# A change to a kernel

A Trainium2 kernel in Tile for eight cores. Each change is traced through the code before it is run; then its result is given, and at the end why.

## The inputs

From the reference program:

~~~python
D_MODEL = 1024
BATCH = 1
SEQ = 256
DEPTH = 2
EPS = 1e-6
SB_HEADS = 8
SB_HEAD_DIM = D_MODEL // 16
SB_WIDTH = SB_HEADS * SB_HEAD_DIM
SB_BLOCK = 128
GLA_HEADS = 4
GLA_DV = D_MODEL // 8
GLA_DK = GLA_DV // 2
GLA_KW = GLA_HEADS * GLA_DK
GLA_VW = GLA_HEADS * GLA_DV
GLA_GATE_RANK = 16
GLA_GATE_NORM = 16.0
GLA_CHUNK = 64
AB_SPLITS = [SB_WIDTH, 2 * SB_WIDTH, 3 * SB_WIDTH,
             3 * SB_WIDTH + GLA_KW, 3 * SB_WIDTH + 2 * GLA_KW,
             3 * SB_WIDTH + 2 * GLA_KW + GLA_VW,
             3 * SB_WIDTH + 2 * GLA_KW + 2 * GLA_VW]
AB_IN = 3 * SB_WIDTH + 2 * GLA_KW + 2 * GLA_VW + GLA_GATE_RANK
AB_MIX = SB_WIDTH + GLA_VW
SGU_WIDTH = 2 * D_MODEL
SGU_GROUPS = 8
SGU_GROUP_DIM = SGU_WIDTH // SGU_GROUPS
SGU_CHUNK = 128
PEER_HEADS = 8
PEER_TOPK = 16
N_KEYS = 128
N_EXPERTS = N_KEYS * N_KEYS
PEER_QDIM = 256
PEER_QHALF = PEER_QDIM // 2
PEER_TOKEN_BLOCK = 128
kernel_name = "hybrid_sb_gla_sgu_peer"
_drawn_inputs = setup_float32
def setup_float32(seed: int = 0) -> dict:
    key = jax.random.key(0)
    ks = jax.random.split(key, 20)
    n_even = (DEPTH + 1) // 2
    n_odd = DEPTH // 2
    nrm = jax.random.normal
    f32 = jnp.float32
    return {
        "x": nrm(ks[0], (BATCH, SEQ, D_MODEL), f32),
        "norm_mix": 1.0 + 0.02 * nrm(ks[1], (DEPTH, D_MODEL), f32),
        "norm_ffn": 1.0 + 0.02 * nrm(ks[2], (DEPTH, D_MODEL), f32),
        "ab_w_in": nrm(ks[3], (n_even, D_MODEL, AB_IN), f32) * D_MODEL ** -0.5,
        "ab_w_alpha2": nrm(ks[4], (n_even, GLA_GATE_RANK, GLA_KW), f32) * GLA_GATE_RANK ** -0.5,
        "ab_b_alpha2": 0.1 * nrm(ks[5], (n_even, GLA_KW), f32),
        "ab_gla_norm": 1.0 + 0.02 * nrm(ks[6], (n_even, GLA_VW), f32),
        "ab_w_out": nrm(ks[7], (n_even, AB_MIX, D_MODEL), f32) * AB_MIX ** -0.5,
        "c_w_in": nrm(ks[8], (n_odd, D_MODEL, 2 * SGU_WIDTH), f32) * D_MODEL ** -0.5,
        "c_v_norm": 1.0 + 0.02 * nrm(ks[9], (n_odd, SGU_WIDTH), f32),
        "c_w_spatial": nrm(ks[10], (n_odd, SGU_GROUPS, SGU_CHUNK, SGU_CHUNK), f32) * SGU_CHUNK ** -0.5,
        "c_b_spatial": 1.0 + 0.02 * nrm(ks[11], (n_odd, SGU_GROUPS, SGU_CHUNK), f32),
        "c_w_out": nrm(ks[12], (n_odd, SGU_WIDTH, D_MODEL), f32) * SGU_WIDTH ** -0.5,
        "peer_w_q": nrm(ks[13], (DEPTH, D_MODEL, PEER_HEADS * PEER_QDIM), f32) * D_MODEL ** -0.5,
        "peer_subkeys": nrm(ks[14], (DEPTH, PEER_HEADS, 2, N_KEYS, PEER_QHALF), f32) * PEER_QHALF ** -0.5,
        "peer_u": nrm(ks[15], (DEPTH, N_EXPERTS, D_MODEL), f32) * D_MODEL ** -0.5,
        "peer_v": nrm(ks[16], (DEPTH, N_EXPERTS, D_MODEL), f32) * PEER_HEADS ** -0.5,
        "final_norm": 1.0 + 0.02 * nrm(ks[17], (D_MODEL,), f32),
    }
def setup_float32(seed=0):
    import zlib
    import numpy as np
    out = dict(_drawn_inputs(seed))
    spreads = {}
    factors = {}
    for name, (base, spread) in spreads.items():
        noise = np.random.default_rng([zlib.crc32(name.encode()), seed]).standard_normal(out[name].shape)
        drawn = base * np.exp(spread * noise) if base else spread * noise
        out[name] = __import__('jax').numpy.asarray(drawn.astype(out[name].dtype))
    for name, factor in factors.items():
        out[name] = (out[name] * factor).astype(out[name].dtype)
    return out
def setup_inputs():
    return {k: jnp.asarray(v).astype(jnp.bfloat16) for k, v in setup_float32(0).items()}
~~~

## The kernel

This version passes the check below. Parts that the changes do not touch are left out, as marked.

~~~python
import concourse.bass as bass
import concourse.tile as tile
from concourse import mybir
ALL = ("core_a", "core_b", "hbm")
F32 = mybir.dt.float32
BF = mybir.dt.bfloat16
U16 = mybir.dt.uint16
U32 = mybir.dt.uint32
I32 = mybir.dt.int32
AF = mybir.ActivationFunctionType
OP = mybir.AluOpType
AX = mybir.AxisListType
GROUPS = [list(range(8))]
EPS = 1e-6
NEG = -3.0e38
def input_shard_spec():
    quad = ("core_a", "core_b")
    return {
        "peer_w_q": (None, None, ALL),
        "peer_subkeys": (None, ALL, None, None, None),
        "peer_u": (None, ALL, None),
        "peer_v": (None, ALL, None),
# ... lines 23 to 32 left out
PMASK = 0xFFFFFF00
FR = mybir.dt.float32r
def kernel(tc, ins, outs):
    nc = tc.nc
    out = outs[0]
    pid = nc.sync.partition_id()
    from contextlib import ExitStack
    with ExitStack() as ctx:
        cp = ctx.enter_context(tc.sbuf_pool(name="const", bufs=1))
        wk = ctx.enter_context(tc.sbuf_pool(name="work", bufs=1))
        up = ctx.enter_context(tc.sbuf_pool(name="ustage", bufs=4))
        utp = ctx.enter_context(tc.sbuf_pool(name="ut", bufs=16))
        vp = ctx.enter_context(tc.sbuf_pool(name="v", bufs=16))
        ps = ctx.enter_context(tc.psum_pool(name="ps", bufs=4))
        pt = ctx.enter_context(tc.psum_pool(name="pt", bufs=2))
        py = ctx.enter_context(tc.psum_pool(name="py", bufs=2))
        def psum(shape, dt=F32):
            return ps.tile(shape, dt, name="pg")
        def lnexp():
            nc.scalar.preload_act_table_set("natural_log_exp_and_others")
        lnexp()
        xt = wk.tile([128, 2, 1024], BF, name="yrecv")
# ... lines 55 to 57 left out
        winb = wk.tile([128, 8, 576], BF, name="winb")
        win = cp.tile([128, 8, 576], FR, name="win")
# ... lines 60 to 77 left out
        gst = cp.tile([40, 128], BF, name="gst")
# ... lines 79 to 81 left out
        wal = cp.tile([16, 64], BF, name="wal")
        nc.scalar.dma_start(out=wal[:], in_=ins["ab_w_alpha2"][0])
        vec = cp.tile([128, 4], BF, name="vec")
# ... lines 85 to 89 left out
        xot = cp.tile([128, 2, 128], BF, name="xot")
        nc.sync.dma_start(out=xot[:], in_=xsrc[:, :, bass.ds(pid * 128, 128)])
        wo = cp.tile([128, 8, 128], BF, name="wo")
        nc.sync.dma_start(out=wo[0:64], in_=ins["ab_w_out"][0, 0:512, :].rearrange("(r p) c -> p r c", p=64))
        nc.sync.dma_start(out=wo[64:128], in_=ins["ab_w_out"][0, 512:1024, :].rearrange("(r p) c -> p r c", p=64))
        def load_route(l):
            sk = wk.tile([128, 2, 128], BF, name="sk")
            nc.sync.dma_start(out=sk[:], in_=ins["peer_subkeys"][l, 0].rearrange("h n d -> n h d"))
            wqb = wk.tile([128, 8, 256], BF, name="wqb")
            nc.sync.dma_start(out=wqb[:], in_=ins["peer_w_q"][l].rearrange("(j p) c -> p j c", p=128))
            return sk, wqb
        ident = cp.tile([128, 128], BF, name="ident")
        nc.gpsimd.memset(ident[:], 0.0)
        nc.gpsimd.affine_select(out=ident[:], in_=ident[:], compare_op=OP.not_equal, fill=1.0, base=0,
                                pattern=[[-1, 128]], channel_multiplier=1)
        ones = cp.tile([128, 128], BF, name="ones")
        nc.vector.memset(ones[:], 1.0)
        onesr = cp.tile([128, 128], FR, name="onesr")
        nc.vector.tensor_copy(onesr[:], ones[:])
        onesd = cp.tile([128, 128], BF, name="onesd")
        nc.vector.memset(onesd[:], 1.0 / 1024.0)
        onesv = cp.tile([128, 128], BF, name="onesv")
        nc.vector.memset(onesv[:], 1.0 / 128.0)
        tri = cp.tile([128, 128], BF, name="tri")
        nc.gpsimd.affine_select(out=tri[:], in_=ones[:], compare_op=OP.is_ge, fill=0.0, base=0,
                                pattern=[[-1, 128]], channel_multiplier=1)
        negm = cp.tile([128, 384], BF, name="negm")
# ... lines 117 to 120 left out
        biasm = cp.tile([128, 128], BF, name="biasm")
# ... lines 122 to 124 left out
        cmf = cp.tile([128, 128], BF, name="cmf")
# ... lines 126 to 128 left out
        cmask = cp.tile([128, 2, 128], U16, name="cmask")
        for i in range(2):
            nc.vector.tensor_copy(cmask[:, i], cmf[:])
        epst = cp.tile([128, 1], F32, name="epst")
        nc.vector.memset(epst[:], EPS)
        scT = wk.tile([128, 2, 128], BF, name="scT")
        nc.vector.memset(scT[:], 0.0)
        k2 = wk.tile([128, 3, 64], BF, name="k2")
        nc.vector.memset(k2[:], 0.0)
        gp = pt.tile([128, 1024], BF, name="tr")
        nc.tensor.transpose(gp[:, 0:40], gst[:], ident[0:40, 0:40])
        gains = cp.tile([128, 40], F32, name="gains")
        nc.vector.tensor_copy(gains[:], gp[:, 0:40])
        vecf = cp.tile([128, 4], F32, name="vecf")
        nc.vector.tensor_copy(vecf[:], vec[:])
        def rstd_from(dst, src, scale):
            nc.scalar.activation(dst, src, AF.Ln, bias=epst[0:dst.shape[0], 0:1], scale=scale)
            nc.scalar.activation(dst, dst, AF.Exp, scale=-0.5)
        ss = wk.tile([128, 2], F32, name="ss")
        ta = wk.tile([128, 4, 256], F32, name="o1")
        tb = wk.tile([128, 4, 256], F32, name="o2")
        td = wk.tile([128, 4, 256], F32, name="sq")
        te = wk.tile([128, 1024], F32, name="ws", bufs=2)
# ... lines 152 to 159 left out
        junk = wk.tile([128, 1024], BF, name="ws", bufs=2)
        rs0 = wk.tile([128, 2], F32, name="rs0")
        xg = wk.tile([128, 8, 256], FR, name="xall")
# ... lines 163 to 165 left out
        for i in range(2):
            tp = pt.tile([128, 1024], BF, name="tr")
            for j in range(8):
                nc.tensor.transpose(tp[:, j * 128:(j + 1) * 128], xt[:, i, j * 128:(j + 1) * 128], ident[:])
            nc.vector.tensor_tensor(xg[:, :, i * 128:(i + 1) * 128], tp[:].rearrange("p (j t) -> p j t", j=8),
                                    gains[:, 0:8].unsqueeze(2).to_broadcast([128, 8, 128]), OP.mult)
        diag = wk.tile([128, 2, 128], FR, name="wr", bufs=2)
        for i in range(2):
            nc.vector.tensor_scalar(diag[:, i], ident[:], rs0[:, i:i + 1], None, OP.mult)
        rbp = py.tile([128, 256], F32, name="yp")
        nc.tensor.matmul(rbp[:], lhsT=onesr[:], rhs=diag[:].rearrange("p i t -> p (i t)"), start=True, stop=True)
        rb0 = wk.tile([128, 256], F32, name="rstd")
        nc.scalar.activation(rb0[:], rbp[:], AF.Copy)
        xo_ps = pt.tile([128, 1024], BF, name="tr")
        for i in range(2):
            nc.tensor.transpose(xo_ps[:, i * 128:(i + 1) * 128], xot[:, i], ident[:])
        xown = cp.tile([128, 256], FR, name="xown")
# ... lines 183 to 195 left out
        H = slice(64, 128)
        qT = wk.tile([128, 256], BF, name="qT")
        kT = wk.tile([128, 256], BF, name="kT")
        alr = wk.tile([16, 256], BF, name="alr")
# ... lines 200 to 210 left out
        vtok = wk.tile([128, 2, 192], BF, name="vtok")
        for i in range(2):
            nc.scalar.activation(vtok[:, i], pV[:, i, 64:256], AF.Copy, scale=rs0[:, i:i + 1])
        laps = pt.tile([128, 256], F32, name="tr")
# ... lines 215 to 227 left out
        k2T = wk.tile([128, 256], BF, name="k2T")
        nc.vector.tensor_tensor(qT[H], qn[H], eb[H], OP.mult)
        nc.vector.tensor_tensor(kT[H], kn[H], en[H], OP.mult)
        nc.vector.tensor_tensor(k2T[H], kn[H], kd[H], OP.mult)
        zp = psum([128, 384])
        nc.tensor.matmul(zp[:, 0:256], lhsT=kT[0:64, 0:128], rhs=qT[0:64, :], start=True, stop=True)
        nc.tensor.matmul(zp[:, 256:384], lhsT=kT[0:64, 128:256], rhs=qT[0:64, 128:256], start=True, stop=True)
        nc.scalar.activation(za[:], zp[:], AF.Abs)
        nc.scalar.activation(za[:], za[:], AF.Exp, scale=-1.0)
        nc.scalar.activation(za[:], za[:], AF.Ln, bias=1.0)
        nc.vector.scalar_tensor_tensor(za[:], zp[:], 0.0, za[:], OP.max, OP.add)
        nls = wk.tile([128, 384], BF, name="nls")
# ... lines 240 to 248 left out
        at = wk.tile([128, 384], BF, name="at")
        nc.scalar.activation(at[:], sp[:], AF.Exp)
        mixT = wk.tile([128, 256], BF, name="mixT")
        osb = py.tile([128, 256], F32, name="yp")
        nc.tensor.matmul(osb[0:64, :], lhsT=vtok[:, 0, 0:64], rhs=at[:, 0:256], start=True, stop=False)
        nc.tensor.matmul(osb[0:64, 128:256], lhsT=vtok[:, 1, 0:64], rhs=at[:, 256:384], start=False, stop=True)
        nc.vector.tensor_copy(mixT[0:64], osb[0:64])
        gsc = psum([128, 2, 128])
# ... lines 257 to 260 left out
        k2p = pt.tile([128, 1024], BF, name="tr")
# ... lines 262 to 269 left out
        Sb = wk.tile([128, 3, 128], BF, name="Sb")
# ... lines 271 to 282 left out
        osq = wk.tile([128, 256], BF, name="osq")
        nc.scalar.activation(osq[:], og[:], AF.Square)
        msq = pt.tile([128, 256], F32, name="tr")
# ... lines 286 to 294 left out
        nc.vector.scalar_tensor_tensor(mixT[H], og[H], vecf[H, 1:2], eg[H], OP.mult, OP.mult)
        def allgather(dst, src, pattern="R p f -> S p R f"):
            with tc.collective(replica_groups=GROUPS, shared_outs=[dst], sems=1) as cc:
                (recv,) = cc.sems
                inc = cc.remote_dma_broadcast_einops(dst, src, remote_sem=recv, repeat=pattern)
                cc.wait_inc(recv, inc, acquire=[dst])
        def alltoall(dst, src, pattern="R p S f -> S p R f"):
            with tc.collective(replica_groups=GROUPS, shared_outs=[dst], sems=1) as cc:
                (recv,) = cc.sems
                inc = cc.remote_dma_broadcast_einops(dst, src, remote_sem=recv, rearrange=pattern)
                cc.wait_inc(recv, inc, acquire=[dst])
        def share():
            xall = wk.tile([128, 8, 256], FR, name="xall")
            allgather(xall[:], xown[:])
            return xall
        def stats(xall):
            sq = wk.tile([128, 8, 256], BF, name="sq")
            for k in range(4):
                nc.scalar.activation(sq[:, 2 * k:2 * k + 2], xall[:, 2 * k:2 * k + 2], AF.Square)
            mt = pt.tile([128, 2], F32, name="tr")
            for i in range(2):
                for j in range(8):
                    nc.tensor.matmul(mt[:, i:i + 1], lhsT=sq[:, j, i * 128:(i + 1) * 128], rhs=onesd[:, 0:1],
                                     start=j == 0, stop=j == 7)
            rt = wk.tile([128, 2], F32, name="rt")
            rstd_from(rt[:], mt[:], 1.0)
            mp = py.tile([128, 256], F32, name="yp")
            for j in range(8):
                nc.tensor.matmul(mp[:], lhsT=onesd[:], rhs=sq[:, j], start=j == 0, stop=j == 7)
            rb = wk.tile([128, 256], F32, name="rstd")
            rstd_from(rb[:], mp[:], 1.0)
            return rt, rb
        mixall = wk.tile([128, 8, 256], BF, name="hT")
        allgather(mixall[:], mixT[:])
        op_ = psum([128, 256])
        for r in range(8):
            nc.tensor.matmul(op_[:], lhsT=wo[:, r], rhs=mixall[:, r], start=r == 0, stop=r == 7)
        nc.vector.tensor_tensor(xown[:], xown[:], op_[:], OP.add)
        iota = cp.tile([128, 128], U32, name="iota")
        nc.gpsimd.iota(iota[:], pattern=[[1, 128]], base=0, channel_multiplier=0)
        code = cp.tile([128, 112], U32, name="code")
        nc.gpsimd.iota(code[:, 0:64], pattern=[[1, 64]], base=0, channel_multiplier=0)
        nc.gpsimd.iota(code[:, 64:112], pattern=[[16, 12], [1, 4]], base=64, channel_multiplier=0)
        iota16 = cp.tile([128, 16, 16], BF, name="iota16")
        nc.gpsimd.iota(iota16[:], pattern=[[1, 16], [0, 16]], base=0, channel_multiplier=0,
                       allow_small_or_imprecise_dtypes=True)
        iotar = cp.tile([128, 128, 16], BF, name="iotar")
        nc.gpsimd.iota(iotar[:], pattern=[[1, 128], [0, 16]], base=0, channel_multiplier=0,
                       allow_small_or_imprecise_dtypes=True)
        uT, vt = [{}, {}], [{}, {}]
        def load_uv(l, i):
            ut = up.tile([128, 1024], BF, name="u")
            nc.sync.dma_start(out=ut[:], in_=ins["peer_u"][l, i * 128:(i + 1) * 128, :])
            tp = pt.tile([128, 1024], BF, name="tr")
            for j in range(8):
                nc.tensor.transpose(tp[:, j * 128:(j + 1) * 128], ut[:, j * 128:(j + 1) * 128], ident[:])
            t = utp.tile([128, 8, 128], BF, name="uT")
            nc.scalar.activation(t[:], tp[:].rearrange("p (j e) -> p j e", j=8), AF.Copy)
            uT[l][i] = t
        def load_v(l, i):
            t = vp.tile([128, 1024], BF, name="v")
            nc.sync.dma_start(out=t[:], in_=ins["peer_v"][l, i * 128:(i + 1) * 128, :])
            vt[l][i] = t
        def route_weights(l, raw):
            sk, wqb = raw
            tp = pt.tile([128, 1024], BF, name="tr")
            for h in range(2):
                nc.tensor.transpose(tp[:, h * 128:(h + 1) * 128], sk[:, h], ident[:])
            skT = wk.tile([128, 256], FR, name="skT")
            nc.vector.tensor_copy(skT[:], tp[:, 0:256])
            wq = wk.tile([128, 8, 256], FR, name="wq")
            for j in range(8):
                nc.scalar.activation(wq[:, j], wqb[:, j], AF.Copy, scale=gains[:, 16 + 8 * l + j:17 + 8 * l + j])
            return skT, wq
        def peer(l, xall, skT, wq, mid=None):
            qp = psum([128, 2, 256])
            for f in range(2):
                for j in range(8):
                    nc.tensor.matmul(qp[:, f], lhsT=wq[:, j, f * 128:(f + 1) * 128], rhs=xall[:, j], start=j == 0, stop=j == 7)
            qb = wk.tile([128, 2, 256], FR, name="qb")
            nc.vector.tensor_copy(qb[:], qp[:])
            emb = wk.tile([128, 2, 2, 128], F32, name="o1")
            val = wk.tile([128, 2, 2, 16], F32, name="val")
            rep = wk.tile([128, 2, 2, 128], F32, name="o2")
            for i in range(2):
# ... lines 380 to 383 left out
                nc.vector.scalar_tensor_tensor(emb[:, i].bitcast(U32), scv.bitcast(U32), U8MASK,
                                               iota[:].unsqueeze(1).to_broadcast([128, 2, 128]),
                                               OP.bitwise_and, OP.bitwise_or)
            rt, rb = stats(xall)
            h = wk.tile([128, 8, 256], BF, name="hT")
            xgb = wk.tile([128, 8, 256], BF, name="ysend")
            nc.gpsimd.tensor_tensor(xgb[:], xall[:],
                                    gains[:, 16 + 8 * l:24 + 8 * l].unsqueeze(2).to_broadcast([128, 8, 256]), OP.mult)
            nc.gpsimd.tensor_tensor(h[:], xgb[:], rb[:].unsqueeze(1).to_broadcast([128, 8, 256]), OP.mult)
# ... lines 393 to 398 left out
            cand = wk.tile([128, 2, 112], F32, name="cand")
            crep = wk.tile([128, 2, 112], F32, name="crep")
            best = wk.tile([128, 2, 16], F32, name="best")
# ... lines 402 to 415 left out
            sel = wk.tile([128, 2, 3, 16], BF, name="sel")
            nb = wk.tile([128, 2], F32, name="nb")
            es = wk.tile([128, 2], F32, name="es")
            ex = wk.tile([128, 2, 16], F32, name="ex")
            nc.vector.scalar_tensor_tensor(nb[:].unsqueeze(2), best[:, :, 0:1], -1.0, rt[:].unsqueeze(2), OP.mult, OP.mult)
            for i in range(2):
                nc.scalar.activation(ex[:, i], best[:, i], AF.Exp, scale=rt[:, i:i + 1], bias=nb[:, i:i + 1],
                                     accum_out=es[:, i:i + 1])
            ab = wk.tile([128, 2, 2, 16], U32, name="ab")
            fi = wk.tile([128, 2, 2, 16], U32, name="fi")
            abf = wk.tile([128, 2, 2, 16], BF, name="abf")
            fif = wk.tile([128, 2, 2, 16], BF, name="fif")
# ... lines 428 to 433 left out
            dec = wk.tile([128, 4, 16, 16], BF, name="sq")
            nc.vector.tensor_tensor(dec[:], abf[:].rearrange("p i f k -> p (i f) k").unsqueeze(2).to_broadcast([128, 4, 16, 16]),
                                    iota16[:].unsqueeze(1).to_broadcast([128, 4, 16, 16]), OP.is_equal)
            nc.vector.tensor_tensor(dec[:], dec[:],
                                    fif[:].rearrange("p i f c -> p (i f) c").unsqueeze(3).to_broadcast([128, 4, 16, 16]), OP.mult)
            nc.vector.reciprocal(es[:], es[:])
            nc.vector.tensor_tensor(sel[:, :, 2], ex[:], es[:].unsqueeze(2).to_broadcast([128, 2, 16]), OP.mult)
            with nc.allow_low_precision(reason="sum of one index below 128, exact in bf16"):
                nc.vector.tensor_reduce(sel[:, :, 0:2], dec[:].rearrange("p (i f) c k -> p i f k c", i=2), AX.X, OP.add)
            A = wk.tile([128, 16, 256], BF, name="A")
            def act(i):
                p = psum([128, 2, 256])
                for k in range(2):
                    for j in range(8):
                        nc.tensor.matmul(p[:, k], lhsT=uT[l][i + k][:, j], rhs=h[:, j], start=j == 0, stop=j == 7)
                nc.scalar.activation(A[:, i:i + 2], p[:], AF.Gelu)
            tp = pt.tile([128, 1024], BF, name="tr")
# ... lines 451 to 453 left out
            ssend = wk.tile([16, 8, 3, 32], BF, name="ssend")
            nc.vector.tensor_copy(ssend[:], tp[0:16, 0:768].rearrange("p (v s t) -> p s v t", v=3, s=8))
            rsel = wk.tile([128, 3, 32], BF, name="rsel")
            alltoall(rsel[:].rearrange("p v t -> p (v t)"), ssend[:].rearrange("p s v t -> p s (v t)"), "R k S f -> S (R k) f")
            act(0)
            act(2)
            Av = A[:].rearrange("p i (r h t) -> p h i r t", r=8, h=2)
            wrs = []
            for hf in range(2):
                ts = slice(hf * 16, hf * 16 + 16)
                o1 = wk.tile([128, 128, 16], BF, name="o1")
                o2 = wk.tile([128, 128, 16], BF, name="o2")
                def bcast(v):
                    return rsel[:, v, ts].unsqueeze(1).to_broadcast([128, 128, 16])
                nc.vector.tensor_tensor(o2[:], iotar[:], bcast(1), OP.is_equal)
                nc.vector.tensor_tensor(o1[:], iotar[:], bcast(0), OP.is_equal)
                nc.vector.tensor_tensor(o1[:], o1[:], bcast(2), OP.mult)
                act(4 + hf * 4)
                ws = wk.tile([128, 8, 16, 16], BF, name="ws", bufs=2)
# ... lines 473 to 477 left out
                wr = wk.tile([128, 8, 16, 16], BF, name="wr", bufs=2)
                alltoall(wr[:].rearrange("p r i t -> p r (i t)"), ws[:].rearrange("p s i t -> p s (i t)"))
                wrs.append(wr)
                act(6 + hf * 4)
            act(12)
            act(14)
            if mid is not None:
                mid()
            lnexp()
            ysend = wk.tile([128, 2, 8, 128], BF, name="ysend")
            yr = wk.tile([128, 2, 8, 128], BF, name="yrecv")
            xv = xown[:].rearrange("p (r h t) -> p h r t", r=8, h=2)
            for hf in range(2):
# ... lines 491 to 494 left out
                for d4 in range(2):
                    yp = py.tile([128, 4, 128], F32, name="yp")
# ... lines 497 to 502 left out
                    nc.scalar.activation(ysend[:, hf, d4 * 4:d4 * 4 + 4], yp[:], AF.Copy)
                alltoall(yr[:, hf], ysend[:, hf])
            for hf in range(2):
                yo = psum([128, 128])
                for r in range(8):
                    nc.tensor.matmul(yo[:], lhsT=ident[:], rhs=yr[:, hf, r], start=r == 0, stop=r == 7)
                nc.vector.tensor_tensor(xv[:, hf], xv[:, hf], yo[:].rearrange("p (r t) -> p r t", r=8), OP.add)
        rw = route_weights(0, load_route(0))
        for i in range(16):
            load_uv(0, i)
            load_v(0, i)
        xall = share()
        cwb = wk.tile([128, 8, 512], BF, name="winb")
        cw = cp.tile([128, 8, 512], FR, name="win")
        cwo = cp.tile([128, 16, 128], BF, name="wo")
        wsp = cp.tile([128, 128], BF, name="wsp")
        bsp = cp.tile([128, 128], BF, name="bsp")
        wspT = cp.tile([128, 128], BF, name="wspT")
        nxt = {}
        def prep_c():
            csrc = ins["c_w_in"][0].rearrange("(j p) c -> p j c", p=128)
            nc.sync.dma_start(out=cwb[:, :, 256:512], in_=csrc[:, :, bass.ds(pid * 256 + 2048, 256)])
            nc.sync.dma_start(out=cwb[:, :, 0:256], in_=csrc[:, :, bass.ds(pid * 256, 256)])
            nc.sync.dma_start(out=wsp[:], in_=ins["c_w_spatial"][0, 0])
            nc.sync.dma_start(out=bsp[:], in_=ins["c_b_spatial"][0].to_broadcast([128, 128]))
            nc.sync.dma_start(out=cwo[:], in_=ins["c_w_out"][0].rearrange("(k p) c -> p k c", p=128))
            nxt["raw"] = load_route(1)
            for j in range(8):
                nc.scalar.activation(cw[:, j, 256:512], cwb[:, j, 256:512], AF.Copy, scale=gains[:, 8 + j:9 + j])
            for j in range(8):
                nc.scalar.activation(cw[:, j, 0:256], cwb[:, j, 0:256], AF.Copy, scale=gains[:, 8 + j:9 + j])
            tp = pt.tile([128, 1024], BF, name="tr")
            nc.tensor.transpose(tp[:, 0:128], wsp[:], ident[:])
            nc.vector.tensor_copy(wspT[:], tp[:, 0:128])
            nc.gpsimd.affine_select(out=wspT[:], in_=wspT[:], compare_op=OP.is_ge, fill=0.0, base=0,
                                    pattern=[[1, 128]], channel_multiplier=-1)
        peer(0, xall, *rw, mid=prep_c)
        xall = share()
        vps = psum([128, 2, 256])
        for i in range(2):
            for j in range(8):
                nc.tensor.matmul(vps[:, i], lhsT=xall[:, j, i * 128:(i + 1) * 128], rhs=cw[:, j, 256:512], start=j == 0, stop=j == 7)
        rt, rb = stats(xall)
        ups = psum([128, 2, 256])
        for m in range(2):
            for j in range(8):
                nc.tensor.matmul(ups[:, m], lhsT=cw[:, j, m * 128:(m + 1) * 128], rhs=xall[:, j], start=j == 0, stop=j == 7)
        vg = wk.tile([128, 2, 256], BF, name="vg")
        vsq = wk.tile([128, 2, 256], BF, name="vsq")
        vss = wk.tile([128, 2], F32, name="vss")
# ... lines 553 to 556 left out
        vsa = wk.tile([128, 8, 2], F32, name="vsa")
        allgather(vsa[:], vss[:])
        un = wk.tile([128, 2, 256], F32, name="o1")
        nc.vector.tensor_tensor(un[:], ups[:], rb[:].unsqueeze(1).to_broadcast([128, 2, 256]), OP.mult)
        ug = wk.tile([128, 2, 256], BF, name="ug")
        nc.scalar.activation(ug[:], un[:], AF.Gelu)
        lnexp()
        rv = wk.tile([128, 2], F32, name="rv")
        nc.vector.tensor_reduce(rv[:], vsa[:].rearrange("p r i -> p i r"), AX.X, OP.add)
        rstd_from(rv[:], rv[:], 1.0 / 2048.0)
        wn = wk.tile([128, 2, 128], BF, name="wn")
# ... lines 568 to 574 left out
        zt = wk.tile([128, 2, 256], BF, name="zt")
        mf = wk.tile([128, 2, 256], F32, name="o1")
# ... lines 577 to 581 left out
        gfin = wk.tile([128, 1024], BF, name="winb")
        nc.sync.dma_start(out=gfin[:], in_=ins["final_norm"].rearrange("(o d) -> o d", o=1).to_broadcast([128, 1024]))
        zall = wk.tile([128, 8, 512], BF, name="A")
        allgather(zall[:], zt[:].rearrange("p m t -> p (m t)"))
        rw = route_weights(1, nxt["raw"])
        op_ = psum([128, 256])
        for r in range(8):
            for m in range(2):
                nc.tensor.matmul(op_[:], lhsT=cwo[:, r * 2 + m], rhs=zall[:, r, m * 256:(m + 1) * 256],
                                 start=r + m == 0, stop=r * 2 + m == 15)
        nc.vector.tensor_tensor(xown[:], xown[:], op_[:], OP.add)
        for i in range(16):
            load_uv(1, i)
            load_v(1, i)
        xall = share()
        peer(1, xall, *rw)
        xb = wk.tile([128, 256], BF, name="xb")
        nc.vector.tensor_copy(xb[:], xown[:])
        xf = wk.tile([128, 8, 256], BF, name="hT")
        allgather(xf[:], xb[:])
        ot = wk.tile([128, 2, 1024], BF, name="yrecv")
        fs = wk.tile([128, 2], F32, name="fs")
        odst = out[0].rearrange("(i p) d -> p i d", p=128)
        for i in range(2):
            tp = pt.tile([128, 1024], BF, name="tr")
            for j in range(8):
                nc.tensor.transpose(tp[:, j * 128:(j + 1) * 128], xf[:, j, i * 128:(i + 1) * 128], ident[:])
            junk = wk.tile([128, 1024], BF, name="ws", bufs=2)
# ... lines 610 to 614 left out
~~~

## The check

Each version is built for the chip and then run in the instruction-level simulator with its race detector on. The run must end, and the outputs must be finite and agree with the reference within bounds. A version can fail by a data race, a semaphore race, a deadlock, NaN or inf, wrong values, a read of memory that it has not written, or a refusal by the build. The simulator fills memory that was never written with NaN and refuses most reads of bytes that still belong to an earlier tile. Tile gives a tile its slot at its first write; tiles of one tag take their slots in the order in which the code first writes them, while other ready work may be reordered; a deadlock over slots is found when the kernel is built.

## Change 1, to the kernel above

~~~diff
--- before.py
+++ after.py
@@ -40,12 +40,11 @@
     with ExitStack() as ctx:
         cp = ctx.enter_context(tc.sbuf_pool(name="const", bufs=1))
         wk = ctx.enter_context(tc.sbuf_pool(name="work", bufs=1))
-        up = ctx.enter_context(tc.sbuf_pool(name="ustage", bufs=4))
-        utp = ctx.enter_context(tc.sbuf_pool(name="ut", bufs=16))
-        vp = ctx.enter_context(tc.sbuf_pool(name="v", bufs=16))
+        big = ctx.enter_context(tc.sbuf_pool(name="big", bufs=36))
         ps = ctx.enter_context(tc.psum_pool(name="ps", bufs=4))
         pt = ctx.enter_context(tc.psum_pool(name="pt", bufs=2))
         py = ctx.enter_context(tc.psum_pool(name="py", bufs=2))
+        ctx.enter_context(tc.manual_schedule(engines={mybir.EngineType.SP, mybir.EngineType.PE}))
         def psum(shape, dt=F32):
             return ps.tile(shape, dt, name="pg")
         def lnexp():
@@ -92,12 +91,40 @@
         wo = cp.tile([128, 8, 128], BF, name="wo")
         nc.sync.dma_start(out=wo[0:64], in_=ins["ab_w_out"][0, 0:512, :].rearrange("(r p) c -> p r c", p=64))
         nc.sync.dma_start(out=wo[64:128], in_=ins["ab_w_out"][0, 512:1024, :].rearrange("(r p) c -> p r c", p=64))
+        uraw, uT, vt = [{}, {}], [{}, {}], [{}, {}]
+        def load_u(l, rng):
+            for i in rng:
+                t = big.tile([128, 1024], BF, name="b")
+                nc.sync.dma_start(out=t[:], in_=ins["peer_u"][l, i * 128:(i + 1) * 128, :])
+                uraw[l][i] = t
+        def load_v(l, rng):
+            for i in rng:
+                t = big.tile([128, 1024], BF, name="b")
+                nc.sync.dma_start(out=t[:], in_=ins["peer_v"][l, i * 128:(i + 1) * 128, :])
+                vt[l][i] = t
+        def flip_u(l, rng):
+            for i in rng:
+                tp = pt.tile([128, 1024], BF, name="tr")
+                for j in range(8):
+                    nc.tensor.transpose(tp[:, j * 128:(j + 1) * 128], uraw[l][i][:, j * 128:(j + 1) * 128], ident[:])
+                t = big.tile([128, 8, 128], BF, name="b")
+                if i % 2:
+                    nc.vector.tensor_copy(t[:], tp[:].rearrange("p (j e) -> p j e", j=8))
+                else:
+                    nc.scalar.activation(t[:], tp[:].rearrange("p (j e) -> p j e", j=8), AF.Copy)
+                uT[l][i] = t
+        def hold_loads(ap):
+            t = wk.tile([1, 8], ap.dtype, name="hold", bufs=4)
+            nc.sync.dma_start(out=t[:], in_=ap)
         def load_route(l):
             sk = wk.tile([128, 2, 128], BF, name="sk")
             nc.sync.dma_start(out=sk[:], in_=ins["peer_subkeys"][l, 0].rearrange("h n d -> n h d"))
             wqb = wk.tile([128, 8, 256], BF, name="wqb")
             nc.sync.dma_start(out=wqb[:], in_=ins["peer_w_q"][l].rearrange("(j p) c -> p j c", p=128))
             return sk, wqb
+        raw0 = load_route(0)
+        load_u(0, range(16))
+        cwb = wk.tile([128, 8, 512], BF, name="winb")
         ident = cp.tile([128, 128], BF, name="ident")
         nc.gpsimd.memset(ident[:], 0.0)
         nc.gpsimd.affine_select(out=ident[:], in_=ident[:], compare_op=OP.not_equal, fill=1.0, base=0,
@@ -169,7 +196,7 @@
                 nc.tensor.transpose(tp[:, j * 128:(j + 1) * 128], xt[:, i, j * 128:(j + 1) * 128], ident[:])
             nc.vector.tensor_tensor(xg[:, :, i * 128:(i + 1) * 128], tp[:].rearrange("p (j t) -> p j t", j=8),
                                     gains[:, 0:8].unsqueeze(2).to_broadcast([128, 8, 128]), OP.mult)
-        diag = wk.tile([128, 2, 128], FR, name="wr", bufs=2)
+        diag = wk.tile([128, 2, 128], FR, name="diag")
         for i in range(2):
             nc.vector.tensor_scalar(diag[:, i], ident[:], rs0[:, i:i + 1], None, OP.mult)
         rbp = py.tile([128, 256], F32, name="yp")
@@ -229,6 +256,7 @@
         nc.vector.tensor_tensor(qT[H], qn[H], eb[H], OP.mult)
         nc.vector.tensor_tensor(kT[H], kn[H], en[H], OP.mult)
         nc.vector.tensor_tensor(k2T[H], kn[H], kd[H], OP.mult)
+        flip_u(0, range(0, 2))
         zp = psum([128, 384])
         nc.tensor.matmul(zp[:, 0:256], lhsT=kT[0:64, 0:128], rhs=qT[0:64, :], start=True, stop=True)
         nc.tensor.matmul(zp[:, 256:384], lhsT=kT[0:64, 128:256], rhs=qT[0:64, 128:256], start=True, stop=True)
@@ -253,6 +281,7 @@
         nc.tensor.matmul(osb[0:64, :], lhsT=vtok[:, 0, 0:64], rhs=at[:, 0:256], start=True, stop=False)
         nc.tensor.matmul(osb[0:64, 128:256], lhsT=vtok[:, 1, 0:64], rhs=at[:, 256:384], start=False, stop=True)
         nc.vector.tensor_copy(mixT[0:64], osb[0:64])
+        flip_u(0, range(2, 4))
         gsc = psum([128, 2, 128])
         for i in range(2):
             nc.tensor.matmul(gsc[:, i], lhsT=kT[H, i * 128:(i + 1) * 128], rhs=qT[H, i * 128:(i + 1) * 128],
@@ -306,26 +335,31 @@
         def share():
             xall = wk.tile([128, 8, 256], FR, name="xall")
             allgather(xall[:], xown[:])
-            return xall
-        def stats(xall):
-            sq = wk.tile([128, 8, 256], BF, name="sq")
-            for k in range(4):
-                nc.scalar.activation(sq[:, 2 * k:2 * k + 2], xall[:, 2 * k:2 * k + 2], AF.Square)
-            mt = pt.tile([128, 2], F32, name="tr")
-            for i in range(2):
-                for j in range(8):
-                    nc.tensor.matmul(mt[:, i:i + 1], lhsT=sq[:, j, i * 128:(i + 1) * 128], rhs=onesd[:, 0:1],
-                                     start=j == 0, stop=j == 7)
+            sqo = wk.tile([128, 256], BF, name="sqo")
+            nc.scalar.activation(sqo[:], xown[:], AF.Square)
+            mt = py.tile([128, 2], F32, name="yp")
+            for i in range(2):
+                nc.tensor.matmul(mt[:, i:i + 1], lhsT=sqo[:, i * 128:(i + 1) * 128], rhs=onesd[:, 0:1], start=True, stop=True)
+            ms = wk.tile([128, 2], F32, name="ms")
+            nc.vector.tensor_copy(ms[:], mt[:])
+            msa = wk.tile([128, 8, 2], F32, name="msa")
+            allgather(msa[:], ms[:])
+            return xall, msa
+        def stats(msa):
             rt = wk.tile([128, 2], F32, name="rt")
-            rstd_from(rt[:], mt[:], 1.0)
-            mp = py.tile([128, 256], F32, name="yp")
-            for j in range(8):
-                nc.tensor.matmul(mp[:], lhsT=onesd[:], rhs=sq[:, j], start=j == 0, stop=j == 7)
+            nc.vector.tensor_reduce(rt[:], msa[:].rearrange("p r i -> p i r"), AX.X, OP.add)
+            rstd_from(rt[:], rt[:], 1.0)
+            diag = wk.tile([128, 2, 128], FR, name="diag")
+            for i in range(2):
+                nc.vector.tensor_scalar(diag[:, i], ident[:], rt[:, i:i + 1], None, OP.mult)
+            rbp = py.tile([128, 256], F32, name="yp")
+            nc.tensor.matmul(rbp[:], lhsT=onesr[:], rhs=diag[:].rearrange("p i t -> p (i t)"), start=True, stop=True)
             rb = wk.tile([128, 256], F32, name="rstd")
-            rstd_from(rb[:], mp[:], 1.0)
+            nc.scalar.activation(rb[:], rbp[:], AF.Copy)
             return rt, rb
         mixall = wk.tile([128, 8, 256], BF, name="hT")
         allgather(mixall[:], mixT[:])
+        flip_u(0, range(4, 8))
         op_ = psum([128, 256])
         for r in range(8):
             nc.tensor.matmul(op_[:], lhsT=wo[:, r], rhs=mixall[:, r], start=r == 0, stop=r == 7)
@@ -341,20 +375,6 @@
         iotar = cp.tile([128, 128, 16], BF, name="iotar")
         nc.gpsimd.iota(iotar[:], pattern=[[1, 128], [0, 16]], base=0, channel_multiplier=0,
                        allow_small_or_imprecise_dtypes=True)
-        uT, vt = [{}, {}], [{}, {}]
-        def load_uv(l, i):
-            ut = up.tile([128, 1024], BF, name="u")
-            nc.sync.dma_start(out=ut[:], in_=ins["peer_u"][l, i * 128:(i + 1) * 128, :])
-            tp = pt.tile([128, 1024], BF, name="tr")
-            for j in range(8):
-                nc.tensor.transpose(tp[:, j * 128:(j + 1) * 128], ut[:, j * 128:(j + 1) * 128], ident[:])
-            t = utp.tile([128, 8, 128], BF, name="uT")
-            nc.scalar.activation(t[:], tp[:].rearrange("p (j e) -> p j e", j=8), AF.Copy)
-            uT[l][i] = t
-        def load_v(l, i):
-            t = vp.tile([128, 1024], BF, name="v")
-            nc.sync.dma_start(out=t[:], in_=ins["peer_v"][l, i * 128:(i + 1) * 128, :])
-            vt[l][i] = t
         def route_weights(l, raw):
             sk, wqb = raw
             tp = pt.tile([128, 1024], BF, name="tr")
@@ -366,13 +386,22 @@
             for j in range(8):
                 nc.scalar.activation(wq[:, j], wqb[:, j], AF.Copy, scale=gains[:, 16 + 8 * l + j:17 + 8 * l + j])
             return skT, wq
-        def peer(l, xall, skT, wq, mid=None):
+        def peer(l, xall, msa, skT, wq, mid=None, fill=None):
             qp = psum([128, 2, 256])
             for f in range(2):
                 for j in range(8):
                     nc.tensor.matmul(qp[:, f], lhsT=wq[:, j, f * 128:(f + 1) * 128], rhs=xall[:, j], start=j == 0, stop=j == 7)
             qb = wk.tile([128, 2, 256], FR, name="qb")
-            nc.vector.tensor_copy(qb[:], qp[:])
+            xgb = wk.tile([128, 3, 256], BF, name="ysend")
+            nc.gpsimd.tensor_tensor(xgb[:], xall[:, 5:8],
+                                    gains[:, 21 + 8 * l:24 + 8 * l].unsqueeze(2).to_broadcast([128, 3, 256]), OP.mult)
+            rt, rb = stats(msa)
+            nc.scalar.activation(qb[:], qp[:], AF.Copy)
+            h = wk.tile([128, 8, 256], BF, name="hT")
+            nc.gpsimd.tensor_tensor(h[:, 5:8], xgb[:], rb[:].unsqueeze(1).to_broadcast([128, 3, 256]), OP.mult)
+            for j in range(5):
+                nc.vector.scalar_tensor_tensor(h[:, j], xall[:, j], gains[:, 16 + 8 * l + j:17 + 8 * l + j], rb[:],
+                                               OP.mult, OP.mult)
             emb = wk.tile([128, 2, 2, 128], F32, name="o1")
             val = wk.tile([128, 2, 2, 16], F32, name="val")
             rep = wk.tile([128, 2, 2, 128], F32, name="o2")
@@ -384,12 +413,13 @@
                 nc.vector.scalar_tensor_tensor(emb[:, i].bitcast(U32), scv.bitcast(U32), U8MASK,
                                                iota[:].unsqueeze(1).to_broadcast([128, 2, 128]),
                                                OP.bitwise_and, OP.bitwise_or)
-            rt, rb = stats(xall)
-            h = wk.tile([128, 8, 256], BF, name="hT")
-            xgb = wk.tile([128, 8, 256], BF, name="ysend")
-            nc.gpsimd.tensor_tensor(xgb[:], xall[:],
-                                    gains[:, 16 + 8 * l:24 + 8 * l].unsqueeze(2).to_broadcast([128, 8, 256]), OP.mult)
-            nc.gpsimd.tensor_tensor(h[:], xgb[:], rb[:].unsqueeze(1).to_broadcast([128, 8, 256]), OP.mult)
+            A = wk.tile([128, 16, 256], BF, name="A")
+            def act(i):
+                p = psum([128, 2, 256])
+                for k in range(2):
+                    for j in range(8):
+                        nc.tensor.matmul(p[:, k], lhsT=uT[l][i + k][:, j], rhs=h[:, j], start=j == 0, stop=j == 7)
+                nc.scalar.activation(A[:, i:i + 2], p[:], AF.Gelu)
             for i in range(2):
                 for f in range(2):
                     s_ = emb[:, i, f]
@@ -417,10 +447,11 @@
             nb = wk.tile([128, 2], F32, name="nb")
             es = wk.tile([128, 2], F32, name="es")
             ex = wk.tile([128, 2, 16], F32, name="ex")
-            nc.vector.scalar_tensor_tensor(nb[:].unsqueeze(2), best[:, :, 0:1], -1.0, rt[:].unsqueeze(2), OP.mult, OP.mult)
-            for i in range(2):
-                nc.scalar.activation(ex[:, i], best[:, i], AF.Exp, scale=rt[:, i:i + 1], bias=nb[:, i:i + 1],
-                                     accum_out=es[:, i:i + 1])
+            rth = wk.tile([128, 2], F32, name="rth")
+            nc.vector.tensor_scalar(rth[:], rt[:], 0.5, None, OP.mult)
+            nc.vector.scalar_tensor_tensor(nb[:].unsqueeze(2), best[:, :, 0:1], -1.0, rth[:].unsqueeze(2), OP.mult, OP.mult)
+            for i in range(2):
+                nc.scalar.activation(ex[:, i], best[:, i], AF.Tanh, scale=rth[:, i:i + 1], bias=nb[:, i:i + 1])
             ab = wk.tile([128, 2, 2, 16], U32, name="ab")
             fi = wk.tile([128, 2, 2, 16], U32, name="fi")
             abf = wk.tile([128, 2, 2, 16], BF, name="abf")
@@ -436,17 +467,17 @@
                                     iota16[:].unsqueeze(1).to_broadcast([128, 4, 16, 16]), OP.is_equal)
             nc.vector.tensor_tensor(dec[:], dec[:],
                                     fif[:].rearrange("p i f c -> p (i f) c").unsqueeze(3).to_broadcast([128, 4, 16, 16]), OP.mult)
+            den = wk.tile([128, 2, 16], F32, name="den")
+            nc.vector.tensor_scalar(den[:], ex[:], -1.0, 1.0, OP.mult, OP.add)
+            nc.vector.reciprocal(den[:], den[:])
+            nc.vector.scalar_tensor_tensor(ex[:], ex[:], 1.0, den[:], OP.add, OP.mult)
+            nc.vector.tensor_reduce(es[:], ex[:], AX.X, OP.add)
             nc.vector.reciprocal(es[:], es[:])
             nc.vector.tensor_tensor(sel[:, :, 2], ex[:], es[:].unsqueeze(2).to_broadcast([128, 2, 16]), OP.mult)
             with nc.allow_low_precision(reason="sum of one index below 128, exact in bf16"):
                 nc.vector.tensor_reduce(sel[:, :, 0:2], dec[:].rearrange("p (i f) c k -> p i f k c", i=2), AX.X, OP.add)
-            A = wk.tile([128, 16, 256], BF, name="A")
-            def act(i):
-                p = psum([128, 2, 256])
-                for k in range(2):
-                    for j in range(8):
-                        nc.tensor.matmul(p[:, k], lhsT=uT[l][i + k][:, j], rhs=h[:, j], start=j == 0, stop=j == 7)
-                nc.scalar.activation(A[:, i:i + 2], p[:], AF.Gelu)
+            for i in (0, 2, 4, 6):
+                act(i)
             tp = pt.tile([128, 1024], BF, name="tr")
             for i in range(2):
                 for v in range(3):
@@ -455,8 +486,9 @@
             nc.vector.tensor_copy(ssend[:], tp[0:16, 0:768].rearrange("p (v s t) -> p s v t", v=3, s=8))
             rsel = wk.tile([128, 3, 32], BF, name="rsel")
             alltoall(rsel[:].rearrange("p v t -> p (v t)"), ssend[:].rearrange("p s v t -> p s (v t)"), "R k S f -> S (R k) f")
-            act(0)
-            act(2)
+            act(8)
+            act(10)
+            act(12)
             Av = A[:].rearrange("p i (r h t) -> p h i r t", r=8, h=2)
             wrs = []
             for hf in range(2):
@@ -468,7 +500,6 @@
                 nc.vector.tensor_tensor(o2[:], iotar[:], bcast(1), OP.is_equal)
                 nc.vector.tensor_tensor(o1[:], iotar[:], bcast(0), OP.is_equal)
                 nc.vector.tensor_tensor(o1[:], o1[:], bcast(2), OP.mult)
-                act(4 + hf * 4)
                 ws = wk.tile([128, 8, 16, 16], BF, name="ws", bufs=2)
                 for t0 in range(0, 16, 4):
                     wp = psum([128, 4, 128])
@@ -478,11 +509,10 @@
                 wr = wk.tile([128, 8, 16, 16], BF, name="wr", bufs=2)
                 alltoall(wr[:].rearrange("p r i t -> p r (i t)"), ws[:].rearrange("p s i t -> p s (i t)"))
                 wrs.append(wr)
-                act(6 + hf * 4)
-            act(12)
-            act(14)
+                if hf == 0:
+                    act(14)
             if mid is not None:
-                mid()
+                mid(wrs[1])
             lnexp()
             ysend = wk.tile([128, 2, 8, 128], BF, name="ysend")
             yr = wk.tile([128, 2, 8, 128], BF, name="yrecv")
@@ -502,31 +532,35 @@
                                              start=i == 0, stop=i == 15)
                     nc.scalar.activation(ysend[:, hf, d4 * 4:d4 * 4 + 4], yp[:], AF.Copy)
                 alltoall(yr[:, hf], ysend[:, hf])
+            if fill is not None:
+                fill()
             for hf in range(2):
                 yo = psum([128, 128])
                 for r in range(8):
                     nc.tensor.matmul(yo[:], lhsT=ident[:], rhs=yr[:, hf, r], start=r == 0, stop=r == 7)
                 nc.vector.tensor_tensor(xv[:, hf], xv[:, hf], yo[:].rearrange("p (r t) -> p r t", r=8), OP.add)
-        rw = route_weights(0, load_route(0))
-        for i in range(16):
-            load_uv(0, i)
-            load_v(0, i)
-        xall = share()
-        cwb = wk.tile([128, 8, 512], BF, name="winb")
+        rw = route_weights(0, raw0)
+        xall, msa = share()
+        flip_u(0, range(8, 16))
         cw = cp.tile([128, 8, 512], FR, name="win")
-        cwo = cp.tile([128, 16, 128], BF, name="wo")
+        cwo = cp.tile([128, 16, 128], BF, name="cwo")
         wsp = cp.tile([128, 128], BF, name="wsp")
         bsp = cp.tile([128, 128], BF, name="bsp")
         wspT = cp.tile([128, 128], BF, name="wspT")
+        csrc = ins["c_w_in"][0].rearrange("(j p) c -> p j c", p=128)
+        nc.sync.dma_start(out=cwb[:, :, 256:512], in_=csrc[:, :, bass.ds(pid * 256 + 2048, 256)])
+        nc.sync.dma_start(out=cwb[:, :, 0:256], in_=csrc[:, :, bass.ds(pid * 256, 256)])
+        nc.sync.dma_start(out=wsp[:], in_=ins["c_w_spatial"][0, 0])
+        nc.sync.dma_start(out=bsp[:], in_=ins["c_b_spatial"][0].to_broadcast([128, 128]))
+        load_v(0, range(4))
+        hold_loads(xall[0:1, 0, 0:8].bitcast(F32))
+        load_v(0, range(4, 16))
         nxt = {}
-        def prep_c():
-            csrc = ins["c_w_in"][0].rearrange("(j p) c -> p j c", p=128)
-            nc.sync.dma_start(out=cwb[:, :, 256:512], in_=csrc[:, :, bass.ds(pid * 256 + 2048, 256)])
-            nc.sync.dma_start(out=cwb[:, :, 0:256], in_=csrc[:, :, bass.ds(pid * 256, 256)])
-            nc.sync.dma_start(out=wsp[:], in_=ins["c_w_spatial"][0, 0])
-            nc.sync.dma_start(out=bsp[:], in_=ins["c_b_spatial"][0].to_broadcast([128, 128]))
+        def prep_c(last):
+            hold_loads(last[0:1, 0, 0, 0:8])
+            nxt["raw"] = load_route(1)
             nc.sync.dma_start(out=cwo[:], in_=ins["c_w_out"][0].rearrange("(k p) c -> p k c", p=128))
-            nxt["raw"] = load_route(1)
+            load_u(1, range(16))
             for j in range(8):
                 nc.scalar.activation(cw[:, j, 256:512], cwb[:, j, 256:512], AF.Copy, scale=gains[:, 8 + j:9 + j])
             for j in range(8):
@@ -536,13 +570,14 @@
             nc.vector.tensor_copy(wspT[:], tp[:, 0:128])
             nc.gpsimd.affine_select(out=wspT[:], in_=wspT[:], compare_op=OP.is_ge, fill=0.0, base=0,
                                     pattern=[[1, 128]], channel_multiplier=-1)
-        peer(0, xall, *rw, mid=prep_c)
-        xall = share()
+        peer(0, xall, msa, *rw, mid=prep_c, fill=lambda: flip_u(1, range(3)))
+        xall, msa = share()
+        flip_u(1, range(3, 11))
         vps = psum([128, 2, 256])
         for i in range(2):
             for j in range(8):
                 nc.tensor.matmul(vps[:, i], lhsT=xall[:, j, i * 128:(i + 1) * 128], rhs=cw[:, j, 256:512], start=j == 0, stop=j == 7)
-        rt, rb = stats(xall)
+        rt, rb = stats(msa)
         ups = psum([128, 2, 256])
         for m in range(2):
             for j in range(8):
@@ -556,6 +591,7 @@
             nc.scalar.activation(vsq[:, i], vg[:, i], AF.Square, accum_out=vss[:, i:i + 1])
         vsa = wk.tile([128, 8, 2], F32, name="vsa")
         allgather(vsa[:], vss[:])
+        flip_u(1, range(11, 12))
         un = wk.tile([128, 2, 256], F32, name="o1")
         nc.vector.tensor_tensor(un[:], ups[:], rb[:].unsqueeze(1).to_broadcast([128, 2, 256]), OP.mult)
         ug = wk.tile([128, 2, 256], BF, name="ug")
@@ -580,21 +616,21 @@
                                            bsp[:].unsqueeze(1).to_broadcast([128, 2, 128]), OP.mult, OP.add)
         nc.vector.tensor_tensor(zt[:], mf[:], ug[:], OP.mult)
         gfin = wk.tile([128, 1024], BF, name="winb")
-        nc.sync.dma_start(out=gfin[:], in_=ins["final_norm"].rearrange("(o d) -> o d", o=1).to_broadcast([128, 1024]))
         zall = wk.tile([128, 8, 512], BF, name="A")
         allgather(zall[:], zt[:].rearrange("p m t -> p (m t)"))
         rw = route_weights(1, nxt["raw"])
+        flip_u(1, range(12, 16))
         op_ = psum([128, 256])
         for r in range(8):
             for m in range(2):
                 nc.tensor.matmul(op_[:], lhsT=cwo[:, r * 2 + m], rhs=zall[:, r, m * 256:(m + 1) * 256],
                                  start=r + m == 0, stop=r * 2 + m == 15)
         nc.vector.tensor_tensor(xown[:], xown[:], op_[:], OP.add)
-        for i in range(16):
-            load_uv(1, i)
-            load_v(1, i)
-        xall = share()
-        peer(1, xall, *rw)
+        xall, msa = share()
+        hold_loads(xall[0:1, 0, 0:8].bitcast(F32))
+        load_v(1, range(16))
+        nc.sync.dma_start(out=gfin[:], in_=ins["final_norm"].rearrange("(o d) -> o d", o=1).to_broadcast([128, 1024]))
+        peer(1, xall, msa, *rw)
         xb = wk.tile([128, 256], BF, name="xb")
         nc.vector.tensor_copy(xb[:], xown[:])
         xf = wk.tile([128, 8, 256], BF, name="hT")
~~~

### Trace

1. The hunks in order.
 - Pools: `up`, `utp`, `vp` (4, 16, 16 buffers) become `big`, 36 buffers, tag `b`; SP and PE get a manual schedule.
 - Head: `load_u`, `load_v`, `flip_u`, `hold_loads` (tag `hold`, 4 buffers); `raw0` and 16 `peer_u` loads move early; the `cwb` handle moves up.
 - `diag` gets its own tag instead of `wr`.
 - `flip_u(0, ...)` enters at four places, through tag `tr` in PSUM.
 - `share` gathers partial means (`sqo`, `mt` in `yp`, `ms`, `msa`); `stats` rebuilds `rt` and `rb` from `msa`.
 - `peer`: `xgb` shrinks to 3 rows, `h` is split between GpSimd and Vector, the `act` calls move, Exp becomes Tanh with `rth` and `den`.
 - Tail: `cwo` gets its own tag, c-weight loads move out of `prep_c`, `fill` is added, `gfin` loads later.

2. Can 36 slots of tag `b` jam under fixed SP and PE orders? First writes in code order: raw0 takes 1–16, uT0 17–32, v0 33–48, raw1 49–64, then uT1, then v1. The first 36 end at v0[3]. v0[4] needs raw0[0], whose transposes ended in `flip_u(0, range(0, 2))`. v0[15] needs a twelfth release, raw0[11], freed in `flip_u(0, range(8, 16))`, earlier in PE order. raw1[0..3] take the slots of raw0[12..15]; raw1[4..15] need uT0 releases, and `act(14)` is issued before `mid(wrs[1])`. With raw1 and v0 live, 32 slots are held, so the 3 tiles of `fill` fit in the 4 left. The later flips follow the `yp` matmuls that release v0, and v1 meets at most uT1 plus free slots. No cycle appears.

3. Do the new flips block `tr`, which has 2 slots? At `flip_u(0, range(0, 2))`, `laps` may hold one slot; flip 0 takes the other and flip 1 needs a release. The values visibly consumed just above (`eb`, `en`, `kd`) come from left-out lines, so the last reader of `laps` is not printed; nothing printed reads it later. Each flip tile is released by a Scalar copy (even i) or Vector copy (odd i) that needs no later PE instruction. `mt` now uses `yp`, two slots, and is read by `ms` at once. The printed lines close this.

4. Does `hold_loads` read written bytes of a legal shape? `xall[0:1, 0, 0:8].bitcast(F32)` is 8 words into a [1, 8] F32 tile, with no cast. `last[0:1, 0, 0, 0:8]` is 8 bf16 values of `wrs[1]`. Both sources come from collectives with `acquire=[dst]`, and the DMA is a tracked reader. Three calls use four slots of 32 bytes. SP waits there for data whose production needs none of the loads behind it: the v loads feed only the `yp` matmuls, and `load_u(1)` only later flips.

5. Are the statistics the same? `onesd` is 1/1024, so `mt[:, i]` is this core's 128-channel part of the mean square. Summing `msa` over r gives the full mean, with tokens on partitions. `diag` then holds rt on its diagonal, and `onesr.T @ diag` puts rt[t] on every partition: `rb`. Each `mt` column is one complete matmul, so clearing the bank's bits for column 1 leaves column 0's data. The Trainium skill's PSUM page says the flag clears bits, not data. Values agree.

6. Does Tanh give the softmax? With z = rt·(best − max), `ex` = tanh(z/2), `den` = 1/(1 − tanh), and (1 + tanh)/(1 − tanh) = e^z. At z = 0 this is 1; at large negative z it is 0/2 = 0. Since z ≤ 0 up to rounding, the denominator is near 1 or above. `es` is now written by `tensor_reduce` before its reciprocal. This closes.

7. Are all of `h` and the moved buffers written first? GpSimd writes rows 5–7 with gains 21.., Vector rows 0–4 with 16..20; every row is covered, all in SBUF. `rt` and `rb` come before both. `cwb` is first written by DMA after the old `winb` readers, since its early tile() call takes no slot. `gfin` follows `cwb`'s readers in tag order. `cwo` is loaded in `prep_c`, well before its matmuls. No unwritten read.

8. Does SBUF still hold the tags? The old pools held 36 × 2048 = 73728 bytes per partition and `big` holds the same. Growth: `cwo` leaves tag `wo` (4096 becomes 2048 + 4096, so +2048), `diag` 1024, `sqo` 512, `hold` 128, `den` 128, `msa` 64, `ms` and `rth` 8 each: 3920 in all. That is small only if slack exists, so the printed tags are added.

9. Const pool: win 18432; gst 256, wal 128, vec 8, xot 512, wo 2048; ident, ones, onesd, onesv, tri 1280; onesr 512, negm 768, biasm 256, cmf 256, cmask 512, epst 4, gains 160, vecf 16, xown 1024; iota 512, code 448, iota16 512, iotar 4096; cwo 4096; wsp, bsp, wspT 768. Sum 36604.

10. Work pool, large tags: yrecv 4096, winb 9216, wqb 4096, o1, o2 and sq 12288, ws 8192, xall 8192, wr 8192, hT 4096, wq 8192, A 8192, ysend 4096: 78848. Middle tags: sk 512, scT 512, k2 384, rstd 1024, qT, kT, alr, k2T, mixT, osq 3072, vtok, nls, at, Sb 3072, skT 1024, qb 2048, cand and crep 1792, ssend 1536, vg, vsq, ug, zt 4096, wn and xb 1024: 20096. Small old tags: val 256, best 128, sel 192, ex 128, ab and fi 512, abf and fif 256, rsel 192, vsa 64, and eight of 8 bytes, 64: 1792. New: 1872. Sum 102608.

11. Total 36604 + 102608 + 73728 = 212940 bytes. The Trainium skill's SBUF page gives about 208 KiB usable after the 16 KiB descriptor scratch: 212992. That leaves 52 bytes. With slots padded to 32 bytes per partition, ten 8-byte tags add 240, vec 24, vecf 16, epst 28: 308 more, or 213248, which is 256 over. An SBUF tile of a new or larger tag in a left-out line would add to it. Before the change the same sum was about 209280, which fits. The page's "about" leaves the exact limit open by more than this margin.

12. Dataflow, slot order and arithmetic all close on the printed lines; the one place that does not close is space, met at pool allocation before anything runs. The printed tags alone, padded, pass 208 KiB by a hair, so a refusal by the build is the likelier forecast. Should the true limit lie slightly higher, the riskiest access is the slot reuse by `load_u(1, range(16))`, closed by `act(14)` standing ahead of `mid(wrs[1])`.

Verdict before the run: the build refuses it (chance of passing: 45 in 100).

### Result

The version was refused by the build.

~~~text
ValueError: Not enough space for pool "big" with 72 kb per partition, max_allocated=0 in MemoryType.SB. There was 71.59375 kb per partition left
Pool allocated at kernel.py:51
~~~

## Trying a fix

Steps 8 to 12 found this space fault. The message gives 72 kb to `big` and 71.59375 kb left, so 416 bytes are missing. `cwo` in its own tag adds 2048. Its first write follows the `wo` matmuls anyway, so sharing tag `wo` supplies the space and leaves `big` whole.

~~~diff
--- before.py
+++ after.py
@@ -544,5 +544,5 @@
         flip_u(0, range(8, 16))
         cw = cp.tile([128, 8, 512], FR, name="win")
-        cwo = cp.tile([128, 16, 128], BF, name="cwo")
+        cwo = cp.tile([128, 16, 128], BF, name="wo")
         wsp = cp.tile([128, 128], BF, name="wsp")
         bsp = cp.tile([128, 128], BF, name="bsp")
~~~

Tag `wo` grows to 4096 bytes and the separate 2048 vanish, so `big` fits with 1632 bytes over. The new slot wait is for the `wo` matmuls into `op_`, issued on PE before the first `share()`, while the load of `cwo` stands behind `hold_loads` in `prep_c`; no cycle follows. The remaining risk is a fault that the refusal hid: the 36 slots under fixed SP and PE orders, or the left-out readers of tag `tr`. Chance of passing: 77 in 100.

The patched version passed the check.

The run confirms that the 416 bytes were the only obstacle for the check; the patched version was not run on a chip. The patch cures the fault and gives up only `name="cwo"`, with no overlap lost on printed lines. "the separate 2048 vanish" is false: the separate tag held 4096, and the net saving is 2048. `sqo` in tag `osq` would save 512, unproven, since the readers of `osq` likely lie in left-out lines.

## Why change 1 failed

Each tag reserves its largest tile times its buffers, padded, and all SBUF pools open at the same time, as all are here, must fit together; this follows from the pools in the code and the message. With 8-byte slots padded to 32, the change adds 3968 bytes outside `big`, so the kernel before it had 3552 bytes of slack. Shared tags protected it: `cwo` with `wo`, and `diag` with `wr`.

On a chip. The build refuses this version, so no program exists and nothing reaches a chip.

The trace in hindsight. Steps 8 to 11 decided it, by adding every printed tag and then the padding. The recount gives the same 36604, 102608, 212940 and 213248. The sum came to 256 over; the message has 416 bytes missing, so the limit likely lies a little below 212992. The result settles the doubt over "about" 208 KiB: this version does not fit. Step 3 rested partly on left-out lines (the readers of `laps`), so its last sentence, that the printed lines close it, claimed too much. The patched version passed, so the check found no deadlock over slots, as steps 2 and 3 expected, and no second fault.

To carry over. When a change gives tiles new tags or takes them out of a shared one, add up every tag's largest tile times its buffers, slots padded to 32 bytes, against the SBUF limit, even when the growth is under 4 KiB and the big pool itself has not grown.
